# A change to a kernel

A Trainium2 kernel in Tile. Each change is traced through the code before it is run; then its result is given, and at the end why.

## The reference

~~~python
import numpy as np
def setup_inputs():
    batch, heads, seq, dim = (8, 12, 1024, 64)
    return {'Q': np.random.randn(batch, heads, seq, dim).astype(np.float32), 'K': np.random.randn(batch, heads, seq, dim).astype(np.float32), 'V': np.random.randn(batch, heads, seq, dim).astype(np.float32), 'stride': 64}
def reference(Q: np.ndarray, K: np.ndarray, V: np.ndarray, stride: int) -> np.ndarray:
    batch, heads, seq, dim = Q.shape
    scale = 1.0 / np.sqrt(dim)
    result = np.zeros_like(V)
    for i in range(seq):
        attend_positions = np.arange(0, seq, stride)
        q = Q[:, :, i:i + 1, :].copy()
        k = K[:, :, attend_positions, :].copy()
        v = V[:, :, attend_positions, :].copy()
        scores = np.einsum('bhqd,bhkd->bhqk', q, k) * scale
        weights = np.exp(scores - np.max(scores, axis=-1, keepdims=True))
        weights = weights / (np.sum(weights, axis=-1, keepdims=True) + 1e-10)
        result[:, :, i, :] = np.einsum('bhqk,bhkd->bhqd', weights, v)[:, :, 0, :]
    return result.astype(np.float32)
import numpy as _np_drawn
_drawn = setup_inputs
def setup_inputs():
    _np_drawn.random.seed(228257001)
    return _drawn()
~~~

## The kernel

This version passes the check below.

~~~python
import dataclasses
import math
from contextlib import ExitStack
import concourse.bass as bass
import concourse.tile as tile
from concourse import bass_utils, mybir
from concourse._compat import with_exitstack
FP32 = mybir.dt.float32
BF16 = mybir.dt.bfloat16
I16 = mybir.dt.int16
I32 = mybir.dt.int32
AF = mybir.ActivationFunctionType
ALU = mybir.AluOpType
def _ap_with(ap: bass.AP, new_ap, extra_offset: int = 0) -> bass.AP:
    return dataclasses.replace(
        ap, ap=[list(p) for p in new_ap], offset=ap.offset + extra_offset
    )
def _copy(nc, out: bass.AP, in_: bass.AP):
    sides = [
        mybir.BassSymbolicTensorAccessPattern(
            ap=side.ap, dtype=side.dtype, bass_ap=side,
            is_dma=True, for_custom_bir_dma=True,
        )
        for side in (in_, out)
    ]
    return nc.sync.add_instruction(
        mybir.InstDMACopy(
            name=nc.get_next_instruction_name(), engine=mybir.EngineType.SP,
            ins=sides[:1], outs=sides[1:], queue="qSPDynamicHW",
            mode="Copy",
        )
    )
class Program:
    ENGINES = ("PE", "DVE", "ACT", "POOL", "SP")
    def __init__(self, nc, tc):
        self.nc, self.tc, self.ops = nc, tc, []
        self.writer, self.readers = {}, {}
    def op(self, engine, fn, reads=(), writes=(), after=(), lane=None, gate=None, gates=(), looped=False, last=False):
        i = len(self.ops)
        deps, own = set(after), set()
        for k in reads:
            deps.add(self.writer.get(k))
            own.add(self.writer.get(k))
        for k in writes:
            deps.update(self.readers.get(k, ()))
            deps.add(self.writer.get(k))
            own.add(self.writer.get(k))
        deps.discard(None)
        for k in reads:
            self.readers.setdefault(k, []).append(i)
        for k in writes:
            self.writer[k], self.readers[k] = i, []
        self.ops.append(dict(
            engine=engine, fn=fn, lane=lane or engine, deps=deps, own=own,
            gate=gate, gates=gates, last=last, looped=looped,
        ))
        return i
    def plan(self):
        known = {e: {} for e in self.ENGINES}
        before = {e: {} for e in self.ENGINES}
        signals = set()
        carriers = {}
        for i, o in enumerate(self.ops):
            if o["gate"]:
                carriers.setdefault(o["gate"], []).append(i)
        def learn(e, d):
            for k, v in self.ops[d]["done"].items():
                known[e][k] = max(known[e].get(k, -1), v)
        for i, o in enumerate(self.ops):
            e, waits, gate_waits = o["engine"], [], list(o["gates"])
            for gate, n in o["gates"]:
                assert carriers[gate][n - 1] < i, (i, gate, n)
                learn(e, carriers[gate][n - 1])
            for d in sorted(o["deps"], reverse=True):
                p = self.ops[d]
                if p["lane"] == e and (e == "PE" or d not in o["own"]):
                    continue
                if known[e].get(p["lane"], -1) >= d:
                    continue
                assert not o["looped"], ("needs more gates", i, e, d, p["lane"])
                while d is not None and self.ops[d]["gate"]:
                    later = (j for j in range(d + 1, i) if self.ops[j]["lane"] == p["lane"])
                    d = next(later, None)
                if d is None:
                    raise AssertionError(("nothing behind the gate", i, e, p["gate"]))
                else:
                    waits.append(d)
                learn(e, d)
            o["waits"], o["gates"] = waits, gate_waits
            signals.update(waits)
            done = dict(known[e])
            if o["lane"] == e:
                for k, v in before[e].items():
                    done[k] = max(done.get(k, -1), v)
                before[e] = done
            done[o["lane"]] = i
            o["done"] = done
        counts = {}
        for i, o in enumerate(self.ops):
            transfer = o["lane"] != o["engine"]
            o["step"] = 16 if transfer else int(i in signals or o["engine"] == "PE" or o["last"])
            if o["gate"]:
                assert not transfer and i not in signals, (i, o)
                o["step"] = 0
            assert o["step"] or o["gate"] or not o["looped"], (i, o)
            if o["step"]:
                counts[o["lane"]] = counts.get(o["lane"], 0) + o["step"]
            o["count"] = counts.get(o["lane"], 0)
        return counts, list(carriers)
    def emit(self, loop, taken):
        nc = self.nc
        engines = {
            "PE": nc.tensor, "DVE": nc.vector, "ACT": nc.scalar,
            "POOL": nc.gpsimd, "SP": nc.sync,
        }
        counts, names = self.plan()
        sems = {lane: nc.alloc_semaphore(f"at_{lane}") for lane in counts}
        gates = {name: nc.alloc_semaphore(f"gate_{name}") for name in names}
        with self.tc.tile_critical(no_gpsimd_drain=True):
            for e in ("ACT", "DVE", "POOL"):
                engines[e].addr_align(128, max_nops=0)
            begun = False
            for o in self.ops:
                if o["looped"]:
                    if not begun:
                        loop(sems, gates)
                        begun = True
                    continue
                for gate, n in o["gates"]:
                    assert o["engine"] == "PE"
                    engines[o["engine"]].wait_ge(gates[gate], n - begun * taken.get(gate, 0))
                for d in o["waits"]:
                    p = self.ops[d]
                    engines[o["engine"]].wait_ge(sems[p["lane"]], p["count"])
                r = o["fn"]()
                if o["gate"]:
                    r.then_inc(gates[o["gate"]], 1)
                elif o["step"]:
                    r.then_inc(sems[o["lane"]], o["step"])
            nc.sync.wait_ge(sems["ACT"], counts["ACT"])
        stores = [(sems[lane], n) for lane, n in counts.items() if lane.startswith("out")]
        return stores, [*sems.values(), *gates.values()]
@with_exitstack
def kernel_body(
    ctx: ExitStack,
    tc: tile.TileContext,
    Q: bass.AP,
    K: bass.AP,
    V: bass.AP,
    stride: int,
    out: bass.AP,
):
    nc = tc.nc
    B, H, S, D = Q.shape
    NK = S // stride
    scale = 1.0 / math.sqrt(D)
    P = 128
    HG = 4
    NG = B * H // HG
    NC = NG // 2
    SD = S * D
    TURN = 2
    assert B * H == NG * HG and S == 1024 and D == 64 and NK == 16 and NG % TURN == 0
    QBUFS = 10
    OBUFS = 8
    sb = ctx.enter_context(tc.tile_pool(name="sb", bufs=1))
    ps = ctx.enter_context(tc.tile_pool(name="ps", bufs=1, space=bass.MemoryType.PSUM))
    edge = sb.tile([P, 32], FP32, name="edge")
    qn = [sb.tile([P, 32 * D], FP32, name=f"qn{i}") for i in range(QBUFS)]
    out_all = [sb.tile([P, 2, 2, 16, D], FP32, name=f"out_sb{i}") for i in range(OBUFS // 2)]
    out_sb = [out_all[i // 2][:, i % 2] for i in range(OBUFS)]
    k_raw = sb.tile([P, NC, D], FP32, name="k_raw")
    v_raw = sb.tile([P, NC, D], FP32, name="v_raw")
    qb = [sb.tile([P, 32 * D], BF16, name=f"qb{i}") for i in range(2)]
    qt = [sb.tile([P, 32 * D], BF16, name=f"qt{i}") for i in range(2)]
    k_bf = sb.tile([P, NC, D], BF16, name="k_bf")
    k_r = sb.tile([P, NC, D], BF16, name="k_r")
    v_bf = sb.tile([P, NC, D], BF16, name="v_bf")
    v_rep = sb.tile([P, NC, 2, D], BF16, name="v_rep")
    identity = sb.tile([P, P], BF16, name="identity")
    perm_v = sb.tile([P, 2, 2, 2, 2, NK], BF16, name="perm_v")
    s_sel = sb.tile([P, 4], BF16, name="s_sel")
    mask = sb.tile([P, 4, D], BF16, name="mask")
    k_t = sb.tile([P, NG, 2, 4 * NK], BF16, name="k_t")
    v_all = sb.tile([P, NG, 4 * D], BF16, name="v_all")
    top = [sb.tile([P, 32], FP32, name=f"top{i}") for i in range(2)]
    low = sb.tile([P, 32, NK], FP32, name="low")
    ex = [sb.tile([P, 32, NK], FP32, name=f"ex{i}") for i in range(2)]
    total = [sb.tile([P, 32], FP32, name=f"total{i}") for i in range(2)]
    rec = [sb.tile([P, 32], FP32, name=f"rec{i}") for i in range(2)]
    wt = [sb.tile([P, 32, NK], BF16, name=f"wt{i}") for i in range(2)]
    wb_all = sb.tile([P, 2, 8, P], BF16, name="wb_all")
    wb = [wb_all[:, i] for i in range(2)]
    sc_ps = [ps.tile([P, 512], FP32, name=f"sc{i}") for i in range(2)]
    tp_ps = ps.tile([P, 8, D], BF16, name="tp")
    o_ps = ps.tile([P, 4, 512], FP32, name="o")
    prog = Program(nc, tc)
    op = prog.op
    stored = {}
    def load(g):
        n = 32
        op("SP", lambda: _copy(
            nc, qn[g % QBUFS],
            _ap_with(Q, [[HG * SD // n, n], [1, HG * SD // n]], g * HG * SD),
        ), writes=[f"qn{g % QBUFS}{h}" for h in range(2)], lane=f"q{g % QBUFS}")
    kv_src = [[stride * D, P], [2 * HG * SD, NC], [1, D]]
    def load_rows(name, tile_, src, lane):
        op("SP", lambda: nc.sync.dma_start(tile_, _ap_with(src, kv_src)),
           writes=[name], lane=lane)
    load_rows("k_raw", k_raw, K, f"out{OBUFS - 2}")
    load(0)
    load_rows("v_raw", v_raw, V, f"out{OBUFS - 1}")
    for g in range(1, QBUFS):
        load(g)
    op("ACT", lambda: nc.scalar.nop(), gate="freed")
    op("POOL", lambda: nc.gpsimd.memset(identity, 0.0), writes=["identity"])
    op("POOL", lambda: nc.gpsimd.affine_select(
        out=identity, in_=identity, compare_op=ALU.not_equal, fill=1.0, base=0,
        pattern=[[-1, P]], channel_multiplier=1,
    ), reads=["identity"], writes=["identity"])
    id_v = identity.rearrange("p (c b a k) -> p c b a k", c=2, b=2, a=2)
    for c in range(2):
        for a in range(2):
            op("POOL", lambda c=c, a=a: nc.gpsimd.tensor_copy(
                out=perm_v[:, c, a],
                in_=id_v[:, c, :, a].unsqueeze(1).to_broadcast([P, 2, 2, NK]),
            ), reads=["identity"], writes=[f"perm{c}{a}"])
    op("DVE", lambda: nc.vector.memset(k_t, 0.0),
       writes=[f"k_t{m}{c}{s}" for m in range(2) for c in range(2) for s in range(4)])
    op("DVE", lambda: nc.vector.tensor_reduce(
        out=s_sel, in_=identity.rearrange("p (h s k) -> p s h k", h=2, s=4),
        op=ALU.max, axis=mybir.AxisListType.XY,
    ), reads=["identity"], writes=["s_sel"])
    op("POOL", lambda: nc.gpsimd.tensor_copy(
        out=mask, in_=s_sel.unsqueeze(2).to_broadcast([P, 4, D])
    ), reads=["s_sel"], writes=["mask"])
    op("DVE", lambda: nc.vector.memset(wb_all, 0.0),
       writes=[f"wb{i}{a}" for i in range(2) for a in range(2)])
    halves = (slice(0, 4), slice(4, NC))
    def key_rows(m):
        part = halves[m]
        op("ACT", lambda: nc.scalar.copy(k_bf[:, part], k_raw[:, part]),
           reads=["k_raw"], writes=[f"k_bf{m}"])
        op("DVE", lambda: nc.vector.transpose(
            k_r[:, part].rearrange("p n d -> p (n d)").bitcast(I32),
            k_bf[:, part].rearrange("p n d -> p (n d)").bitcast(I32),
        ), reads=[f"k_bf{m}"], writes=[f"k_r{m}"])
    def keys(m, c, h, engine):
        part = halves[m]
        src, dst = 32 * (2 * c + h // 2), 32 * h
        col = 32 * (h % 2) + NK * (h // 2)
        fn = {
            "DVE": nc.vector.tensor_copy, "POOL": nc.gpsimd.tensor_copy, "ACT": nc.scalar.copy,
        }[engine]
        op(engine, lambda: fn(
            k_t[dst : dst + 32, 2 * part.start + c : 2 * part.stop : 2, :, col : col + NK],
            k_r[src : src + 32, part].rearrange(
                "p n (a k f) -> p a n f k", a=2, f=2
            )[:, h % 2],
        ), reads=[f"k_r{m}"], writes=[f"k_t{m}{c}{h}"])
    def value_rows(n):
        rows = o_ps[:, 2 * n : 2 * n + 2, 0 : NC // 2 * D].rearrange("p c (n d) -> p c n d", d=D)
        def products():
            for c in range(2):
                r = nc.tensor.matmul(
                    rows[:, c], lhsT=perm_v[:, c].rearrange("p a i b k -> p (a i b k)"),
                    rhs=v_bf[:, 6 * n : 6 * n + 6], start=True, stop=True,
                )
            return r
        op("PE", products, reads=["v_bf"] + [f"perm{c}{a}" for c in range(2) for a in range(2)],
           writes=[f"o{n}"], gates=[("values", 1)])
        op("DVE", lambda: nc.vector.tensor_copy(
            out=v_rep[:, 6 * n : 6 * n + 6].rearrange("p n c d -> p c n d"), in_=rows
        ), reads=[f"o{n}"], writes=[f"v_rep{n}"])
    def values(n):
        op("POOL", lambda: nc.gpsimd.tensor_tensor(
            out=v_all[:, 2 * n : 2 * n + 2].rearrange("p c (s d) -> p c s d", s=4),
            in0=mask.unsqueeze(1).to_broadcast([P, 2, 4, D]),
            in1=v_rep[:, n].unsqueeze(2).to_broadcast([P, 2, 4, D]),
            op=ALU.mult,
        ), reads=["mask", f"v_rep{n // 6}"], writes=[f"v{n}"])
    half = 16 * D
    def cast(g, shared):
        q, b = qn[g % QBUFS], qb[g % 2]
        if shared:
            op("ACT", lambda: nc.scalar.copy(b[:, half:], q[:, half:]),
               reads=[f"qn{g % QBUFS}1"], writes=[f"qb{g % 2}1"])
            op("POOL", lambda: nc.gpsimd.tensor_copy(out=b[:, 0:half], in_=q[:, 0:half]),
               reads=[f"qn{g % QBUFS}0"], writes=[f"qb{g % 2}0"])
        else:
            op("POOL", lambda: nc.gpsimd.tensor_copy(out=b, in_=q),
               reads=[f"qn{g % QBUFS}{h}" for h in range(2)],
               writes=[f"qb{g % 2}{h}" for h in range(2)])
    def transpose(g):
        k_in = {0: "00", 1: "01", 8: "10", 9: "11"}.get(g)
        words = qt[g % 2].bitcast(I32)
        op("DVE", lambda: nc.vector.transpose(
            _ap_with(words, [words.ap[0], [1, 2], [D, 16], [2, 32]]), qb[g % 2].bitcast(I32),
        ), reads=[f"qb{g % 2}0", f"qb{g % 2}1"] + [f"k_t{k_in}{h}" for h in range(4) if k_in],
           writes=[f"qt{g % 2}"], gate="turned")
    def score_products(g, k):
        for i in range(8):
            for f in range(2):
                r = nc.tensor.matmul(
                    _ap_with(
                        sc_ps[g % 2], [sc_ps[g % 2].ap[0], [64, 2], [1, 32]],
                        extra_offset=128 * (i // 2) + 32 * (i % 2),
                    ),
                    lhsT=_ap_with(qt[g % 2], [qt[g % 2].ap[0], [2, P]], extra_offset=2 * P * i + f),
                    rhs=k_t[:, k, f], start=f == 0, stop=f == 1,
                )
        return r
    def scores(g, looped):
        op("PE", None if looped else lambda: score_products(g, g),
           reads=[f"qt{g % 2}"] + [f"k_t{int(g >= 8)}{g % 2}{h}" for h in range(4)],
           writes=[f"sc{g % 2}"], gates=[("turned", g + 1)], looped=looped)
    def largest(g):
        s = sc_ps[g % 2].rearrange("p (t k) -> p t k", k=NK)
        m = top[g % 2]
        op("DVE", lambda: nc.vector.tensor_reduce(
            out=m, in_=s, op=ALU.max, axis=mybir.AxisListType.X,
        ), reads=[f"sc{g % 2}"], writes=[f"top{g % 2}"])
        op("DVE", lambda: nc.vector.tensor_tensor(
            out=low, in0=s, in1=m.unsqueeze(2).to_broadcast([P, 32, NK]), op=ALU.subtract,
        ), reads=[f"sc{g % 2}", f"top{g % 2}"], writes=["low"])
    def raise_(g):
        op("ACT", lambda: nc.scalar.activation(
            out=ex[g % 2], in_=low, func=AF.Exp, bias=0.0, scale=scale,
        ), reads=["low"], writes=[f"ex{g % 2}"])
    def sums(g):
        t, r = total[g % 2], rec[g % 2]
        op("DVE", lambda: nc.vector.tensor_reduce(
            out=t, in_=ex[g % 2], op=ALU.add, axis=mybir.AxisListType.X,
        ), reads=[f"ex{g % 2}"], writes=[f"total{g % 2}"])
        op("DVE", lambda: nc.vector.reciprocal(r, t),
           reads=[f"total{g % 2}"], writes=[f"rec{g % 2}"])
    def weights(g):
        op("POOL", lambda: nc.gpsimd.tensor_tensor(
            out=wt[g % 2], in0=ex[g % 2],
            in1=rec[g % 2].unsqueeze(2).to_broadcast([P, 32, NK]), op=ALU.mult,
        ), reads=[f"ex{g % 2}", f"rec{g % 2}"], writes=[f"wt{g % 2}"], gate="weighted")
    def turn_products(g):
        for c in range(4):
            r = nc.tensor.transpose(
                tp_ps[:, 2 * c : 2 * c + 2].rearrange("p a b -> p (a b)"),
                wt[g % 2][:, 8 * c : 8 * c + 8].rearrange("p t k -> p (t k)"), identity,
            )
        return r
    def turn(g, looped):
        op("PE", None if looped else lambda: turn_products(g),
           reads=[f"wt{g % 2}", "identity"], writes=["tp0", "tp1"], gates=[("weighted", g + 1)], looped=looped)
    def spread(g):
        for a in range(2):
            rows = slice(64 * a, 64 * a + 64)
            op("ACT", lambda rows=rows: nc.scalar.copy(wb[g % 2][rows, :, rows], tp_ps[rows]),
               reads=[f"tp{a}"], writes=[f"wb{g % 2}{a}"], gate="copied" if a else None)
    def output_products(g, k, n):
        for c in range(2 * n, 2 * n + 2):
            for u in range(2):
                r = nc.tensor.matmul(
                    _ap_with(
                        o_ps, [o_ps.ap[0], [128, 2], [256, 2], [1, D]],
                        extra_offset=512 * c + D * u,
                    ),
                    lhsT=wb[g % 2][:, 2 * c + u], rhs=v_all[:, k], start=True, stop=True,
                )
        return r
    def outputs(g, n, looped):
        op("PE", None if looped else lambda: output_products(g, g, n),
           reads=[f"wb{g % 2}0", f"wb{g % 2}1", f"v{g // 2}"], writes=[f"o{n}"],
           gates=[[("copied", g + 1)], [("freed", g + 1)]][n], looped=looped)
    def evict(g, n):
        to = out_sb[g % OBUFS].rearrange("p b (c x) d -> p c b (x d)", c=4)[:, 2 * n : 2 * n + 2]
        op("ACT", lambda: nc.scalar.copy(
            to, o_ps[:, 2 * n : 2 * n + 2].rearrange("p c (b x) -> p c b x", b=2),
        ), reads=[f"o{n}"], writes=[f"out{g % OBUFS}{n}"],
           after=[stored[g - OBUFS]] if g >= OBUFS else [], last=g == NG - 1 and n == 1)
        if n and g + 1 < NG:
            op("ACT", lambda: nc.scalar.nop(), reads=[f"out{g % OBUFS}{n}"], gate="freed")
    def send(g, n):
        o = out_sb[g % OBUFS]
        return _copy(
            nc,
            _ap_with(out, [[16 * D, P], [2 * SD, 2 * n], [1, 16 * D]], g * HG * SD),
            _ap_with(o, [o.ap[0], [1, 1], [1, 32 * n * D]]),
        )
    def store(g, n):
        both = range(g, g + n)
        sent = op("SP", lambda: send(g, n), lane=f"out{g % OBUFS}",
                  reads=[f"out{i % OBUFS}{c}" for i in both for c in range(2)])
        stored.update((i, sent) for i in both)
    key_rows(0)
    key_rows(1)
    for h in range(4):
        keys(0, 0, h, "DVE" if h >= 2 else "ACT")
    cast(0, True)
    transpose(0)
    for h in range(4):
        keys(0, 1, h, "DVE" if h >= 2 else "ACT")
    scores(0, False)
    cast(1, True)
    transpose(1)
    scores(1, False)
    op("POOL", lambda: nc.gpsimd.tensor_copy(out=v_bf, in_=v_raw), reads=["v_raw"],
       writes=["v_bf"], gate="values")
    value_rows(0)
    value_rows(1)
    cast(2, True)
    values(0)
    looped_groups = NG - TURN
    for g in range(NG):
        looped = g < looped_groups
        largest(g)
        raise_(g)
        if g + 2 < NG:
            transpose(g + 2)
        sums(g)
        if g + 3 < NG:
            cast(g + 3, False)
        if 1 <= g <= 4:
            for h in range(2):
                keys(1, (g - 1) // 2, 2 * ((g - 1) % 2) + h, "DVE" if h else "ACT")
        weights(g)
        if g % 2 == 0 and g // 2 + 1 < NC:
            values(g // 2 + 1)
        if g + 2 < NG:
            scores(g + 2, looped)
        if g >= 1:
            evict(g - 1, 0)
        turn(g, looped)
        spread(g)
        if g >= 1:
            evict(g - 1, 1)
            if g - 1 + QBUFS < NG:
                load(g - 1 + QBUFS)
            if g - 1 < NG - QBUFS:
                store(g - 1, 1)
            elif (g - 1) % 2 and g - 1 < NG - 2:
                store(g - 2, 2)
            elif g - 1 == NG - 2:
                store(g - 1, 1)
        outputs(g, 0, looped)
        outputs(g, 1, looped)
    evict(NG - 1, 0)
    evict(NG - 1, 1)
    def pe_stream(sems, gates):
        pe = nc.tensor
        done = sems["PE"]
        with pe.Fori(0, looped_groups // TURN) as turn_:
            for j in range(TURN):
                pe.wait_ge(gates["turned"], j + 3)
                score_products(j, turn_ * TURN + (j + 2)).then_inc(done, 1)
                pe.wait_ge(gates["weighted"], j + 1)
                turn_products(j).then_inc(done, 1)
                pe.wait_ge(gates["copied"], j + 1)
                output_products(j, turn_ * TURN + j, 0).then_inc(done, 1)
                pe.wait_ge(gates["freed"], j + 1)
                output_products(j, turn_ * TURN + j, 1).then_inc(done, 1)
            for name in ("turned", "weighted", "copied", "freed"):
                pe.sem_inc(gates[name], -TURN)
    taken = dict.fromkeys(("turned", "weighted", "copied", "freed"), looped_groups)
    pending, sems = prog.emit(pe_stream, taken)
    with tc.tile_critical(sync_engine=mybir.EngineType.Pool, no_gpsimd_drain=True) as landed:
        for sem, n in pending:
            nc.gpsimd.wait_ge(sem, n)
        nc.clear_and_free_semaphores(sems)
    tc.no_sync_barrier()
    end = send(NG - 1, 1)
    tc.declare_no_dep(end.ins, landed, reason="waits for the older stores alone")
_INS = ['Q', 'K', 'V', 'stride']
_OUTS = [((8, 12, 1024, 64), 'float32')]
_NUMBERS = {'stride': 64}
def kernel(**inputs):
    import numpy as _np
    import concourse.bacc as _bacc
    import concourse.tile as _tile
    from concourse import mybir as _mybir
    from concourse.bass_utils import run_bass_kernel_spmd as _run
    nc = _bacc.Bacc("TRN2", target_bir_lowering=False, num_devices=1)
    arrays, args = {}, []
    for name in _INS:
        if name in _NUMBERS:
            args.append(_NUMBERS[name])
            continue
        a = _np.ascontiguousarray(inputs[name])
        if a.dtype.kind in "iu":
            a = a.astype(_np.int64)
        arrays[f"in_{name}_dram"] = a
        args.append(nc.dram_tensor(f"in_{name}_dram", a.shape, _mybir.dt.from_np(a.dtype), kind="ExternalInput").ap())
    for i, (shape, dtype) in enumerate(_OUTS):
        dt = _mybir.dt.from_np(_np.dtype(dtype))
        args.append(nc.dram_tensor(f"out_{i}_dram", shape, dt, kind="ExternalOutput").ap())
    with _tile.TileContext(nc) as tc:
        kernel_body(tc, *args)
    r = _run(nc, [arrays], core_ids=[0])
    got = tuple(r.results[0][f"out_{i}_dram"] for i in range(len(_OUTS)))
    return got[0]
~~~

## The check

Each version is built for the chip and then run in the instruction-level simulator with its race detector on. The run must end, and the outputs must be finite and agree with the reference within bounds. A version can fail by a data race, a semaphore race, a deadlock, NaN or inf, wrong values, a read of memory that it has not written, or a refusal by the build. The simulator fills memory that was never written with NaN and refuses most reads of bytes that still belong to an earlier tile. Tile gives a tile its slot at its first write; tiles of one tag take their slots in the order in which the code first writes them, while other ready work may be reordered; a deadlock over slots is found when the kernel is built.

## Change 1, to the kernel above

~~~diff
--- before.py
+++ after.py
@@ -212,7 +212,6 @@
     load_rows("v_raw", v_raw, V, f"out{OBUFS - 1}")
     for g in range(1, QBUFS):
         load(g)
-    op("ACT", lambda: nc.scalar.nop(), gate="freed")
     op("POOL", lambda: nc.gpsimd.memset(identity, 0.0), writes=["identity"])
     op("POOL", lambda: nc.gpsimd.affine_select(
         out=identity, in_=identity, compare_op=ALU.not_equal, fill=1.0, base=0,
@@ -353,9 +352,9 @@
         for a in range(2):
             rows = slice(64 * a, 64 * a + 64)
             op("ACT", lambda rows=rows: nc.scalar.copy(wb[g % 2][rows, :, rows], tp_ps[rows]),
-               reads=[f"tp{a}"], writes=[f"wb{g % 2}{a}"], gate="copied" if a else None)
-    def output_products(g, k, n):
-        for c in range(2 * n, 2 * n + 2):
+               reads=[f"tp{a}"], writes=[f"wb{g % 2}{a}"])
+    def output_products(g, k):
+        for c in range(4):
             for u in range(2):
                 r = nc.tensor.matmul(
                     _ap_with(
@@ -365,18 +364,17 @@
                     lhsT=wb[g % 2][:, 2 * c + u], rhs=v_all[:, k], start=True, stop=True,
                 )
         return r
-    def outputs(g, n, looped):
-        op("PE", None if looped else lambda: output_products(g, g, n),
-           reads=[f"wb{g % 2}0", f"wb{g % 2}1", f"v{g // 2}"], writes=[f"o{n}"],
-           gates=[[("copied", g + 1)], [("freed", g + 1)]][n], looped=looped)
-    def evict(g, n):
-        to = out_sb[g % OBUFS].rearrange("p b (c x) d -> p c b (x d)", c=4)[:, 2 * n : 2 * n + 2]
-        op("ACT", lambda: nc.scalar.copy(
-            to, o_ps[:, 2 * n : 2 * n + 2].rearrange("p c (b x) -> p c b x", b=2),
-        ), reads=[f"o{n}"], writes=[f"out{g % OBUFS}{n}"],
-           after=[stored[g - OBUFS]] if g >= OBUFS else [], last=g == NG - 1 and n == 1)
-        if n and g + 1 < NG:
-            op("ACT", lambda: nc.scalar.nop(), reads=[f"out{g % OBUFS}{n}"], gate="freed")
+    def outputs(g, looped):
+        op("ACT", lambda: nc.scalar.nop(), reads=[f"wb{g % 2}0", f"wb{g % 2}1"],
+           gate="copied")
+        op("PE", None if looped else lambda: output_products(g, g),
+           reads=[f"wb{g % 2}0", f"wb{g % 2}1", f"v{g // 2}"], writes=["o0", "o1"],
+           gates=[("copied", g + 1)], looped=looped)
+    def evict(g):
+        to = out_sb[g % OBUFS].rearrange("p b (c x) d -> p c b (x d)", c=4)
+        op("ACT", lambda: nc.scalar.copy(to, o_ps.rearrange("p c (b x) -> p c b x", b=2)),
+           reads=["o0", "o1"], writes=[f"out{g % OBUFS}"],
+           after=[stored[g - OBUFS]] if g >= OBUFS else [], last=g == NG - 1)
     def send(g, n):
         o = out_sb[g % OBUFS]
         return _copy(
@@ -387,7 +385,7 @@
     def store(g, n):
         both = range(g, g + n)
         sent = op("SP", lambda: send(g, n), lane=f"out{g % OBUFS}",
-                  reads=[f"out{i % OBUFS}{c}" for i in both for c in range(2)])
+                  reads=[f"out{i % OBUFS}" for i in both])
         stored.update((i, sent) for i in both)
     key_rows(0)
     key_rows(1)
@@ -407,58 +405,60 @@
     value_rows(1)
     cast(2, True)
     values(0)
-    looped_groups = NG - TURN
-    for g in range(NG):
-        looped = g < looped_groups
-        largest(g)
-        raise_(g)
-        if g + 2 < NG:
-            transpose(g + 2)
-        sums(g)
-        if g + 3 < NG:
-            cast(g + 3, False)
-        if 1 <= g <= 4:
+    DEPTH = 3
+    turns = (NG - DEPTH) // TURN
+    ahead = 1
+    def queue(g):
+        for n in range(g + QBUFS + ahead if g else QBUFS, g + QBUFS + ahead + 1):
+            if n < NG:
+                load(n)
+        if g < NG - QBUFS or g == NG - 2:
+            store(g, 1)
+        elif g % 2 and g < NG - 2:
+            store(g - 1, 2)
+    for i in range(NG + DEPTH + 1):
+        looped = DEPTH <= i < DEPTH + turns * TURN
+        if 2 <= i < NG - 1:
+            cast(i + 1, False)
+        if 2 <= i < NG:
+            transpose(i)
+        if 0 <= i - DEPTH < NG:
+            turn(i - DEPTH, looped)
+        if 2 <= i < NG:
+            scores(i, looped)
+        if 1 <= i <= NG:
+            largest(i - 1)
+        if 0 <= i - 2 < NG:
+            sums(i - 2)
+            weights(i - 2)
+        if i % 2 and 1 <= (i + 1) // 2 < NC:
+            values((i + 1) // 2)
+        if 2 <= i <= 5:
             for h in range(2):
-                keys(1, (g - 1) // 2, 2 * ((g - 1) % 2) + h, "DVE" if h else "ACT")
-        weights(g)
-        if g % 2 == 0 and g // 2 + 1 < NC:
-            values(g // 2 + 1)
-        if g + 2 < NG:
-            scores(g + 2, looped)
-        if g >= 1:
-            evict(g - 1, 0)
-        turn(g, looped)
-        spread(g)
-        if g >= 1:
-            evict(g - 1, 1)
-            if g - 1 + QBUFS < NG:
-                load(g - 1 + QBUFS)
-            if g - 1 < NG - QBUFS:
-                store(g - 1, 1)
-            elif (g - 1) % 2 and g - 1 < NG - 2:
-                store(g - 2, 2)
-            elif g - 1 == NG - 2:
-                store(g - 1, 1)
-        outputs(g, 0, looped)
-        outputs(g, 1, looped)
-    evict(NG - 1, 0)
-    evict(NG - 1, 1)
+                keys(1, (i - 2) // 2, 2 * ((i - 2) % 2) + h, "DVE" if h else "ACT")
+        if 0 <= i - DEPTH < NG:
+            spread(i - DEPTH)
+        if 0 <= i - DEPTH - 1:
+            evict(i - DEPTH - 1)
+            queue(i - DEPTH - 1)
+        if 0 <= i - DEPTH < NG:
+            outputs(i - DEPTH, looped)
+        if 1 <= i <= NG:
+            raise_(i - 1)
     def pe_stream(sems, gates):
         pe = nc.tensor
         done = sems["PE"]
-        with pe.Fori(0, looped_groups // TURN) as turn_:
+        with pe.Fori(0, turns) as turn_:
             for j in range(TURN):
-                pe.wait_ge(gates["turned"], j + 3)
-                score_products(j, turn_ * TURN + (j + 2)).then_inc(done, 1)
                 pe.wait_ge(gates["weighted"], j + 1)
                 turn_products(j).then_inc(done, 1)
+                pe.wait_ge(gates["turned"], j + 1 + DEPTH)
+                score_products(j + DEPTH, turn_ * TURN + (j + DEPTH)).then_inc(done, 1)
                 pe.wait_ge(gates["copied"], j + 1)
-                output_products(j, turn_ * TURN + j, 0).then_inc(done, 1)
-                pe.wait_ge(gates["freed"], j + 1)
-                output_products(j, turn_ * TURN + j, 1).then_inc(done, 1)
-            for name in ("turned", "weighted", "copied", "freed"):
+                output_products(j, turn_ * TURN + j).then_inc(done, 1)
+            for name in ("turned", "weighted", "copied"):
                 pe.sem_inc(gates[name], -TURN)
-    taken = dict.fromkeys(("turned", "weighted", "copied", "freed"), looped_groups)
+    taken = dict.fromkeys(("turned", "weighted", "copied"), turns * TURN)
     pending, sems = prog.emit(pe_stream, taken)
     with tc.tile_critical(sync_engine=mybir.EngineType.Pool, no_gpsimd_drain=True) as landed:
         for sem, n in pending:
~~~

### Trace

1. The diff, in order.
 - The initial "freed" nop goes, and with it that gate.
 - `spread`: the second copy loses `gate="copied"`.
 - `output_products` covers all four banks of `o_ps` in one PE op.
 - `outputs`: a new ACT nop carries "copied", reading `wb` keys. One PE op writes o0 and o1.
 - `evict`: one ACT copy of all four banks, key `out{g%8}`. The nop that followed it goes.
 - `store`: keys renamed.
 - Schedule: DEPTH=3, turns=(24-3)//2=10, i runs 0..27, and looped i is 3..22. Loads go out through `queue`.
 - `pe_stream`: three waits and three PE increments per group. `taken` is 20 for each gate.

2. Does the PE loop match the planned order? Per iteration the plan has turn(i-3), scores(i), outputs(i-3). The stream has `turn_products(j)`, `score_products(j + DEPTH, ...)`, `output_products(j, ...)`. At i=3, j=0 it uses wt0, qt1/sc1 with k=3, then wb0 with v index 0. At i=4, j=1 it uses wt1, qt0/sc0 with k=4. The last trip, turn_=9, covers i=21 and 22. Parities agree, and each op increments by one as `count` assumes.

3. Gate values. First trip: turned>=4 is transpose(3), weighted>=1 is weights(0), copied>=1 is nop(0). After -2, turned>=4 stands for six in all, which scores(5) needs. After ten turns, i=23 has scores(23) waiting 24-20=4 and turn(20) waiting 21-20=1. These fit.

4. Does `plan` refuse a looped op ("needs more gates")?
 - scores(i) needs largest(i-2) on DVE. It precedes transpose(i), whose "turned" carrier is learned. The k_t1 writers are learned through transpose(8) and transpose(9); those keys are written at i=2..5.
 - turn(g) needs the tp readers spread(g-1), learned from copied(g-1) in the preceding outputs(g-1).
 - outputs(g) needs v{g//2}, written at iteration 2(g//2)-1, before weights(g).
 - outputs(0) needs the v_rep copies on DVE, learned from transpose(2) in scores(2).
 - outputs(g) needs evict(g-1) on ACT. `plan` takes this as learned because the carrier nop(g) has a higher index and `done[ACT]=i`.
 No assertion fires.

5. Can "nothing behind the gate" fire in the tail? raise_(22) at i=23 overwrites ex0, read by weights(20), and no ungated POOL op follows. But spread(20) in that iteration already taught ACT about turn(20), and so about weights(20). raise_(23) has spread(21) in the same way. sums(22) learns it from scores(23) through largest(23), and sums(23) from raise_(23). The assertion is not reached.

6. Loads and stores. queue(0) issues load(10) and load(11), whose ring readers cast(0) and cast(1) came earlier. In general load(g+11) waits for cast(g+1). Stores: g=0..13 singly, 14/15 up to 20/21 in pairs, 22 alone, 23 by the final `send`. evict(22) finds `stored[14]`. The ring closes with `after=[stored[g - OBUFS]]`.

7. Shapes of the merged eviction. `o_ps` is [128,4,512], giving p c b x of [128,4,2,256]. The target has c=4, b=2 and x*d=4*64=256. ACT reads PSUM and writes SBUF, which is legal. Each matmul still spans 2x2x64=256 columns within one bank.

8. What does the removed block take away? Before, outputs(g,1) waited on "freed", raised by a nop that read `out{g}{n}` and so waited for the second evict copy to finish. outputs(g,0) was protected because evict(g-1,0) stood before the spread copy that itself carried "copied". That increment belonged to an engine instruction, and the ACT queue is strict FIFO. Question: what now holds outputs(g) behind evict(g-1)?

9. ACT order at i=4 (g=1): spread(1) a=0, spread(1) a=1, evict(0), nop(1), raise_(3). The nop is `op("ACT", lambda: nc.scalar.nop(), reads=[f"wb{g % 2}0", f"wb{g % 2}1"], gate="copied")`. Its deps are the two spread copies. Sorted in reverse, it waits for the count of spread a=1 and learns a=0. The out0 key written by evict(0) is not among its reads, so no wait names evict(0).

10. Does evict(0)'s place ahead of the nop help? The Trainium skill's PSUM page says that a nop is a sequencer instruction: the sequencer waits only for earlier instructions to be dispatched, not completed, and an increment on a trailing nop is no completion signal. The nop's semaphore wait is met once spread(1) ends, which is about when evict(0) can begin. The "copied" increment can then fire with evict(0) in flight over 2048 elements per partition.

11. PE side: `pe.wait_ge(gates["copied"], j + 1)` with j=1, then `output_products(1, ...)` writes banks 0..3 of `o_ps` on all 128 partitions. evict(0) reads the same bytes. Does any other PE wait cover evict(0)? weighted(2) comes from POOL. turned(5) comes from transpose(4) on DVE, issued earlier in the iteration and dependent only on qb and scores(2). Neither waits for evict(0). The pair is unordered.

12. evict(g-1) reads o0/o1 written by outputs(g-1), and spread(g), ahead of it on ACT, waits on the PE count for turn(g), which is later on PE, so only the overwrite is open. It repeats for each g=1..23, since every nop reads only `wb`. The non-looped outputs at i>=23 also get no wait, because `plan` learned evict through nop(g).

13. Deadlock check: nop(g) needs spread(g), which needs turn(g) and outputs(g-2). evict(g-1) needs outputs(g-1), earlier on PE. largest(i-1) needs raise_(i-2) from the iteration before. No cycle appears.

14. Weighing: build, counts and gate arithmetic hold. The one fault is the nop standing in for evict's completion. It is first met at i=4, where PE overwrites `o_ps` while ACT reads it: a PSUM bank conflict and an unordered read/write pair. Wrong values might follow, but the race detector should report first. The forecast is a data race.

Verdict before the run: it fails with a data race (chance of passing: 7 in 100).

### Result

The version failed with a data race.

~~~text
PsumBankConflict: PSUM bank conflict (core 0): PE WRITE(o_107) and the earlier Activation READ(o_107) both use PSUM bank 3, partitions 0-31, and nothing orders them: the earlier instruction is Activation instruction #20 and engine PE is only synchronized with Activation instructions through #19.
Prior Instruction I-384 : ACT TensorCopy out=[dt.float32@out_sb0_72_set:[[4096, 128], [256, 4], [1024, 2], [1, 256]]] in=[dt.float32@o_107_set:[[2048, 128], [1, 2048]]]  update:S[at_ACT]++1
Current Instruction I-332 :  PE Matmult out=[dt.float32@o_107_set:[[2048, 128], [128, 2], [256, 2], [1, 64]]] in=[dt.bfloat16@v_all_91_set:R[PE_tmp_1140][[6144, 128], [1, 256]], dt.bfloat16@wb_all_103_set+1024:[[2048, 128], [1, 128]]] start_tensor_calc=True stop_tensor_calc=True tile_size=(128, 128) tile_position=(0, 0) 
~~~

## Trying a fix

Steps 9 to 11 found this fault. Activation instruction #20 is evict(0) reading `o_107`; PE, synchronized only through #19, overwrites it in `output_products(1, ...)`: `wb_all_103_set+1024` is `wb[1]`. The "copied" nop must also wait for `out{(g - 1) % OBUFS}`.

~~~diff
--- before.py
+++ after.py
@@ -366,5 +366,6 @@
         return r
     def outputs(g, looped):
-        op("ACT", lambda: nc.scalar.nop(), reads=[f"wb{g % 2}0", f"wb{g % 2}1"],
+        op("ACT", lambda: nc.scalar.nop(),
+           reads=[f"wb{g % 2}0", f"wb{g % 2}1"] + ([f"out{(g - 1) % OBUFS}"] if g else []),
            gate="copied")
         op("PE", None if looped else lambda: output_products(g, g),
~~~

For g >= 1 the nop's newest own dependency becomes evict(g-1), so `plan` emits a wait on its ACT count, which also covers both spread copies. The added reader meets only later evictions on the same lane and needs no new wait. evict(g-1) needs outputs(g-1), already earlier on PE, so no cycle forms. The remaining risk is a race elsewhere in the reordered schedule that this first report hid; the buffer reuses recounted show none. Chance of passing: 89 in 100.

The patched version passed the check.

The run confirms that the schedule passes once the "copied" nop waits for `evict(g-1)`; the patched version was not run on a chip. The patch cures the fault and keeps the merged output products and eviction. It gives up the unsafe overlap of `outputs(g)` with `evict(g-1)`. Another place, untried, is to issue `evict(g-1)` before `spread(g)` and return the gate to the second spread copy.

## Why change 1 failed

The rule is on the Trainium skill's PSUM page: an increment on a trailing nop does not show that earlier instructions completed, and two engines must not use one bank and quadrant at once. Before the change, the "freed" nop waited for the eviction of o1, and for o0 `evict(g-1, 0)` stood ahead of an engine copy that carried "copied". A chip could be harmed too.

The trace in hindsight. The forecast was right. Steps 8 to 11 decided it: they list the removed protection, read the nop's two keys, place `evict(0)` between spread and nop, and find no other PE wait that covers it. The message confirms the first pair that step 14 named, at i=4.

Step 9's ACT list leaves out the `keys` copy of i=4, which comes before the spreads and changes nothing.

The patched version's pass settles, for the simulator, the doubts of steps 3 to 7 and 13 on gate values, `plan` assertions, load and store rings, shapes and deadlock. Step 12's repetition for later groups was not observed, since the check of the failing version stopped at the first pair.

To carry over. When a gate's increment moves from an engine copy to a nop, or a second gate is folded into it, list every access the gate must cover and check that each one's completion is covered, for example by a wait of the nop, on that access or on a later engine instruction of its in-order queue, by an explicit drain ahead of the nop where the access is its own engine's, or by another wait of the consumer. For a nop, being issued after an access on the same queue is not enough; the copy that carried "copied" before the change was an engine instruction behind `evict(g-1, 0)`.
